# A change to a kernel

A Trainium2 kernel in raw Bass. Each change is traced through the code before it is run; then its result is given, and at the end why.

## The inputs

From the reference program:

~~~python
D_MODEL = 1024
BATCH = 1
SEQ = 512
DEPTH = 1
N_MEM = 256
Q_BLOCK = 128
RMS_EPS = 1e-6
NEG_INF = -1e30
ROPE_THETA = 10000.0
POS_OFFSET_MAX = 1024
DIFF_HEADS = 8
DIFF_HALF_DIM = 32
DIFF_V_DIM = 2 * DIFF_HALF_DIM
DIFF_QK_WIDTH = DIFF_HEADS * 2 * DIFF_HALF_DIM
DIFF_WIDTH = DIFF_HEADS * DIFF_V_DIM
MLA_HEADS = 8
MLA_Q_RANK = 256
MLA_KV_RANK = 128
MLA_NOPE_DIM = 64
MLA_ROPE_DIM = 32
MLA_QK_DIM = MLA_NOPE_DIM + MLA_ROPE_DIM
MLA_V_DIM = 64
MLA_WIDTH = MLA_HEADS * MLA_V_DIM
MIX_WIDTH = DIFF_WIDTH + MLA_WIDTH
IN_SPLITS = (DIFF_QK_WIDTH,
             2 * DIFF_QK_WIDTH,
             2 * DIFF_QK_WIDTH + DIFF_WIDTH,
             2 * DIFF_QK_WIDTH + DIFF_WIDTH + MLA_Q_RANK,
             2 * DIFF_QK_WIDTH + DIFF_WIDTH + MLA_Q_RANK + MLA_KV_RANK)
IN_PROJ_WIDTH = IN_SPLITS[-1] + MLA_ROPE_DIM
MEM_HEADS = 4
MEM_HEAD_DIM = 128
MEM_WIDTH = MEM_HEADS * MEM_HEAD_DIM
N_GROUPS = 4
EXPERTS_PER_GROUP = 8
N_EXPERTS = N_GROUPS * EXPERTS_PER_GROUP
def setup_inputs(seed=0):
    out = dict(first_inputs(seed))
    for name, value in second_inputs(seed + 1).items():
        if name != "x":
            out[name + "_2"] = value
    return out
def setup_inputs(seed=0):
    import zlib
    import numpy as np
    out = dict(_drawn_inputs(seed))
    spreads = {}
    factors = {'diff_lambda_q2': 3.245,
     'diff_lambda_k2': 7.009,
     'norm_cross_g': 8.0,
     'norm_mem_g': 5.101,
     'b_group_router': 5.846,
     'b_expert_router': 3.158,
     'ln_mix_2': 3.029,
     'ln_ffn_2': 2.937,
     'ln_mem_2': 8.0,
     'gdn_norm_2': 5.245,
     'swa_sinks_2': 35.524,
     'ln_kv_2': 8.0}
    for name, (base, spread) in spreads.items():
        noise = np.random.default_rng([zlib.crc32(name.encode()), seed]).standard_normal(out[name].shape)
        drawn = base * np.exp(spread * noise) if base else spread * noise
        out[name] = jnp.asarray(drawn.astype(out[name].dtype))
    for name, factor in factors.items():
        out[name] = (out[name] * factor).astype(out[name].dtype)
    return out
~~~

## The kernel

This version passes the check below. Parts that the changes do not touch are left out, as marked.

~~~python
import math
from collections import defaultdict
from contextlib import ExitStack
import concourse.bass as bass
import numpy as np
from concourse import mybir
F32 = mybir.dt.float32
F32R = mybir.dt.float32r
I32 = mybir.dt.int32
U32 = mybir.dt.uint32
ALU = mybir.AluOpType
ACT = mybir.ActivationFunctionType
AX_X = mybir.AxisListType.X
P = 128
S = 512
D = 1024
KT = D // P
QT = S // P
# ... lines 19 to 26 left out
N_EXPERTS = N_GROUPS * PER_GROUP
EXPERT_FF = 256
SLOTS = 64
NB_MAX = -(-(2 * S + N_EXPERTS * (SLOTS - 1)) // SLOTS)
# ... lines 31 to 36 left out
ROW_W = D + 4
LAMBDA_INIT = 0.8 - 0.6 * math.exp(0.0)
GDN_HEADS, GDN_D = 6, 128
GDN_W = GDN_HEADS * GDN_D
CONV_K = 4
SWA_HEADS, SWA_KV, SWA_DH, SWA_ROT = 12, 2, 64, 16
# ... lines 43 to 100 left out
    def done(self, ins, name, label=None, by=1):
        ins.then_inc(self.sem(name), by)
        self.count[name] = self.count.get(name, 0) + by
        if label is not None:
            self.seen[name, label] = self.count[name]
# ... lines 106 to 109 left out
    def need(self, eng, name, label):
        self.wait(eng, name, self.plan[name, label])
# ... lines 112 to 114 left out
def program(nc, a, plan):
    with ExitStack() as ctx:
        ev = Events(nc, ctx, plan)
        done, need, step = ev.done, ev.need, ev.step
# ... lines 119 to 125 left out
        X, _ = place("x", [P, KT, S], F32)
        AR, ar_at = place("split_acts", [P, 32, S], F32R)
        AF, _ = place("split_acts_as_f32", [P, 32, S], F32, ar_at)
        WRAW, w_at = place("w_raw", [P, RING, 1024], F32)
        WH, _ = place("w_high", [P, SPLIT, 1024], F32R)
        WL, _ = place("w_low", [P, SPLIT, 1024], F32R)
        W_PLACES, _ = place("w_places", [P, RING + 2 * SPLIT, 1024], F32, w_at)
        H, h_at = place("h", [P, 8, S], F32)
        HR, _ = place("h_as_split", [P, 8, S], F32R, h_at)
        R_TILE = H[:, 7, :]
        SC, sc_at = place("scratch", [P, 2, S], F32)
        SCI, _ = place("scratch_as_int", [P, 2, S], I32, sc_at)
        G, g_at = place("g", [P, 24, S], F32)
        GR, _ = place("g_as_split", [P, 24, S], F32R, g_at)
        GI, _ = place("g_as_int", [P, 24, S], I32, g_at)
        CB, _ = place("consts", [P, CONST_W], F32)
        VB, _ = place("vectors", [P, VEC_W], F32)
        ROOTS, _ = place("roots", [P, 64], F32)
        LB, _ = place("lists", [P, LISTS_W], F32)
        COL, col_at = place("columns", [P, 96], F32)
        COLI, _ = place("columns_as_int", [P, 96], I32, col_at)
        COLU, _ = place("columns_as_uint", [P, 96], U32, col_at)
        pairs = [ctx.enter_context(nc.psum_tensor(f"ps_pair{i}", [P, 2, 512], F32)) for i in range(2)]
        ps_t = [ctx.enter_context(nc.psum_tensor(f"ps_turn{i}", [P, 512], F32)) for i in range(2)]
        ps_o, ps_m = (ctx.enter_context(nc.psum_tensor(n, [P, 512], F32)) for n in ("ps_out", "ps_shared"))
        ps_lin, ps_s = ([q[:, i, :] for i in range(2)] for q in pairs)
        def const(name, rows=P):
            o, w = CONST[name]
            return CB[0:rows, o:o + w]
        def col(i, rows=slice(0, P)):
# ... lines 156 to 160 left out
        ident = const("ident")
# ... lines 162 to 176 left out
        def split_high(act, t):
# ... lines 178 to 181 left out
            act.activation(WH[:, t % SPLIT, 0:kt * m], WRAW[:, t % RING, 0:kt * m],
                           ACT.Copy).then_inc(high_ready, 1)
# ... lines 184 to 284 left out
        def taker(dest, waits=None):
            def take(act, j, t, out):
# ... lines 287 to 289 left out
                act.copy(dest(j), out).then_inc(evacuated[t % BANKS], 1)
            return take
        def add_to_x(dve, j, t, out):
            dve.wait_ge(tile_done, t + 1)
            dve.tensor_tensor(X[:, j, :], X[:, j, :], out, ALU.add).then_inc(evacuated[t % BANKS], 1)
# ... lines 295 to 299 left out
        class Norm:
            def __init__(self, name, kt, width, src, gain, dst, high, low, wait_src, wait_dst=None, scale=1.0 / D,
# ... lines 302 to 304 left out
                self.wait_src, self.wait_dst, self.scale = wait_src, wait_dst, scale
# ... lines 306 to 493 left out
        class Deferred(Feed):
            def __init__(self, name, gain, high, low, wait_src):
                super().__init__(name, KT, lambda k: X[:, k, :], gain, high, low, wait_src)
# ... lines 497 to 543 left out
        class On:
            def __init__(self, tensor=None, scalar=None, vector=None, gpsimd=None, sync=None):
                nothing = lambda eng: None
                self.tensor, self.scalar, self.vector = tensor or nothing, scalar or nothing, vector or nothing
                self.gpsimd, self.sync = gpsimd or nothing, sync or nothing
        turns = {"n": 0}
        class Transposes:
# ... lines 551 to 554 left out
            def tensor(self, pe):
                if self.wait_first:
                    self.wait_first(pe)
                for g, (blocks, _, waits) in enumerate(self.groups):
# ... lines 559 to 579 left out
        class Attention:
            def __init__(self, name, heads, kind, scale, scores, probs, turned, pv, out, wait_scores, wait_v,
# ... lines 582 to 692 left out
            def pe_scores(self, pe, n):
# ... lines 694 to 696 left out
                for j, (h, i, r) in enumerate(members):
# ... lines 698 to 700 left out
                    done(pe.matmul(self.member(self.bank(m), j, w), lhs, rhs, start=True, stop=True,
                                   skip_group_check=True), "att_pe", ("scores", m, j))
# ... lines 703 to 747 left out
            def act_exp(self, act, n):
# ... lines 749 to 758 left out
                for j in range(a_):
                    if each:
                        need(act, "att_dve", ("max", m, j))
                    done(act.activation(self.member(self.prob(n), j, w), self.member(self.bank(m), j, w),
                                        ACT.Exp, bias=COL[:, c + j:c + j + 1],
                                        scale=self.scale if self.kind == "full" else -1.0,
# ... lines 765 to 793 left out
            def dve_max(self, dve, n):
# ... lines 795 to 805 left out
                for j in range(a_):
                    need(dve, "att_pe", ("scores", m, j))
                    part = self.member(self.bank(m), j, w)
                    mask, scale = ((minus_dist(i), slope_of(h)) if self.kind == "alibi" else
# ... lines 810 to 835 left out
        MINUS_SINKS = COL[:, 48:48 + SWA_HEADS]
# ... lines 837 to 845 left out
        class HeadNorm:
            def __init__(self, name, tiles, src, parts, scale, finish, wait_src, scratch, wait_tile=None, banks=None):
# ... lines 848 to 850 left out
                self.scale, self.finish, self.wait_src, self.scratch = scale, finish, wait_src, scratch
# ... lines 852 to 868 left out
            def sum(self, k):
# ... lines 870 to 876 left out
            def roots(self):
                def scalar(act):
                    need(act, "hn_pe", (self.name, "sum", self.tiles - 1))
                    done(act.activation(self.root, ps_m[0:self.rows, :], ACT.Sqrt, bias=col(C_EPS, slice(0, self.rows)),
                                        scale=self.scale), "hn_act", (self.name, "root"))
# ... lines 882 to 912 left out
        def early_vector(dve):
            load_waits(dve, "const", "vec", "pos", "posc")
            for i in range(2):
                step(dve, dve.tensor_tensor_reduce(out=SC[:, 0, 32 * i:32 * i + 32],
                                                   in0=vec("lam", 64 * i, 32), in1=vec("lam", 64 * i + 32, 32),
                                                   scale=1.0, scalar=0.0, op0=ALU.mult, op1=ALU.add,
# ... lines 919 to 1001 left out
        class Rope:
            def __init__(self, name, tiles, rows, perm, cos, sin, waits):
# ... lines 1004 to 1098 left out
        def causal_pv(v, heads_per_tile=2):
            def pv(h):
                rows = slice(64 * (h % 2), 64 * (h % 2) + 64)
# ... lines 1102 to 1124 left out
        places = [side[j] for j in range(first, 15) for side in (middle, beside)] + [k_middle[0], k_beside[0]]
# ... lines 1126 to 1132 left out
        places[6].append(On(vector=lambda dve: angles_m.reduced(dve, 0)))
        places[8].append(On(vector=lambda dve: angles_m.wrapped(dve, 0)))
        places[10].append(On(vector=lambda dve: angles_m.turned(dve, 1)))
        places[12] += [squared(1), On(vector=lambda dve: angles_m.reduced(dve, 1))]
        places[14].append(On(vector=lambda dve: angles_m.wrapped(dve, 1)))
        places[16].append(On(vector=lambda dve: (n_cq.part(0).vector(dve), n_cq.part(1).vector(dve))))
        places[17].append(On(vector=early_causal))
        places[20].append(On(scalar=n_ckv.part(0).scalar))
# ... lines 1141 to 1146 left out
        places[22].append(On(tensor=lambda pe: (n_cq.tensor_sum(pe), n_ckv.tensor_sum(pe)), scalar=latent_roots))
        places[23].append(On(vector=lambda dve: (n_cq.vector_root(dve), n_ckv.vector_root(dve))))
        places[24].append(n_cq.spread())
        places[25].append(On(vector=angles_m.signed))
# ... lines 1151 to 1223 left out
        class DiffNorm:
# ... lines 1225 to 1231 left out
            def sum(self, k):
# ... lines 1233 to 1350 left out
        wide_g = G[:, :, :].rearrange("p k s -> p (k s)")
# ... lines 1352 to 1354 left out
        ROWS = wide_g[:, 4 * S:4 * S + QT * ROW_W].rearrange("p (i w) -> p i w", w=ROW_W)
        XB_AT = 4 * S + QT * ROW_W
        XB = wide_g[:, XB_AT:XB_AT + 2 * ROW_W].rearrange("p (q w) -> p q w", w=ROW_W)
        KEEP = XB_AT + 2 * ROW_W
        HT = wide_g[:, KEEP:KEEP + 2 * P].rearrange("p (q c) -> p q c", c=P)
        KEEP += 2 * P
        IDS, ID_X, ID_Y = wide_gi[:, KEEP:KEEP + 33], wide_gi[0:SLOTS, KEEP + 41:KEEP + 42], wide_gu[:, KEEP + 42:KEEP + 43]
        BLK_E, N_BLK = wide_gi[0:1, KEEP + 48:KEEP + 48 + N_MORE], wide_gi[0:1, KEEP + 66:KEEP + 67]
# ... lines 1363 to 1368 stand in the diff
        SEL = G[:, 1, 160:192].rearrange("p (t c) -> p t c", c=8)
        SEL2 = G[:, 1, 192:224].rearrange("p (t c) -> p t c", c=8)
        EXPS = G[:, 1, 224:244].rearrange("p (t c) -> p t c", c=5)
        G1 = G[:, 1, 256:272].rearrange("p (t c) -> p t c", c=4)
        PICK = [G[:, 1, 288 + 32 * q:320 + 32 * q].rearrange("p (t c) -> p t c", c=8) for q in range(2)]
        few = lambda i: G[:, 1, 352 + 4 * i:356 + 4 * i].unsqueeze(2)
# ... lines 1375 to 1378 left out
        NBI = GI[:, 3, 96:128]
        SLOT = G[:, 3, 128:256]
        DEST, FBLK, FROW = (G[:, 3, 256 + 8 * k:264 + 8 * k] for k in range(3))
# ... lines 1382 to 1387 stand in the diff
        RSTD = ROWS[:, :, D:D + 1]
        turn_banks = (ps_t[0], ps_t[1], ps_s[0], ps_s[1])
        ps_logits, ps_ranks = ps_o, ps_m
# ... lines 1391 to 1393 left out
        def make_lists(dve):
            even, odd = -(-N_STATIC // 2), N_STATIC // 2
            blocks = listed("blocks")
# ... lines 1397 to 1453 left out
        def ranks_tensor(pe):
# ... lines 1455 to 1458 left out
            for j in range(1, QT):
                pe.matmul(rank(32 * j, 128), const("ones"), BOTH[:, 0:128 - 32 * j], start=False, stop=(j == QT - 1),
                          skip_group_check=True)
            for j in range(QT):
                last = pe.matmul(rank(128, 160), const("ones"), BOTH[:, 32 * j:32 * j + 32], start=(j == 0),
                                 stop=(j == QT - 1), skip_group_check=True)
            done(last, "route_pe", "ranks")
        def ids_tensor(pe):
            need(pe, "route_dve", "places")
            for c in range(2 * QT):
                for half in (slice(0, SLOTS), slice(SLOTS, P)):
# ... lines 1470 to 1475 stand in the diff
            act.activation(ROOTS[:, 63:64], col(C_EPS), ACT.Silu)
        def router_vector(dve):
            st = lambda ins, label=None: step(dve, ins, "route_dve", label)
            ts, tt = dve.tensor_scalar, dve.tensor_tensor
            wide = lambda f, n: f.to_broadcast([P, QT, n])
            each = lambda name: listed(name).unsqueeze(1).to_broadcast([P, QT, LISTS[name][1]])
# ... lines 1482 to 1500 left out
            first_top(PICK[0], SEL, few(1), "down8", PER_GROUP)
            st(dve.scalar_tensor_tensor(out=SEL2, in0=PICK[0], scalar=-3e38, in1=SEL, op0=ALU.mult, op1=ALU.add))
            first_top(PICK[1], SEL2, few(2), "down8", PER_GROUP)
            for q in range(2):
                st(tt(HOT[:, :, q, :].rearrange("p t (q c) -> p t q c", c=PER_GROUP),
                      G1.unsqueeze(3).to_broadcast([P, QT, N_GROUPS, PER_GROUP]),
                      PICK[q].unsqueeze(2).to_broadcast([P, QT, N_GROUPS, PER_GROUP]), ALU.mult))
# ... lines 1508 to 1513 stand in the diff
            st(dve.tensor_copy(NXF, NBI))
            st(ts(NXF, NXF, -1.0, 0.0, ALU.add, ALU.max))
            st(dve.tensor_tensor_scan(END, const("ones")[:, 0:32], NXF, 0.0, ALU.mult, ALU.add))
            st(tt(DELTA, END, NXF, ALU.subtract))
            st(dve.scalar_tensor_tensor(out=DELTA, in0=DELTA, scalar=float(SLOTS), in1=listed("extra_slot"),
# ... lines 1519 to 1528 left out
            st(ts(DROW, DESTI, SLOTS - 1, None, ALU.bitwise_and))
            st(ts(DBLK, DESTI, SLOT_BITS, None, ALU.arith_shift_right))
            st(dve.tensor_copy(FROW, DROW))
            st(dve.tensor_copy(FBLK, DBLK))
            places = lambda name, n: listed(name).unsqueeze(1).to_broadcast([P, 2 * QT, n])
            st(tt(OF_BLK, places("blocks", NB_MAX), FBLK.unsqueeze(2).to_broadcast([P, 2 * QT, NB_MAX]),
                  ALU.is_equal))
# ... lines 1536 to 1541 stand in the diff
            st(ts(IDS[0:SLOTS, :], OF_SLOT[0:SLOTS, 0:33], 1, None, ALU.arith_shift_right), "ids")
            in_half = CONST["band2"][0] + 7
            st(ts(HALF_ROWS, OF_SLOT, 2.0, CB[:, in_half:in_half + 1], ALU.mult, ALU.add), "slots")
            st(tt(TABLE, END[0:1, :].unsqueeze(1).to_broadcast([1, N_MORE, 32]),
                  const("iota", 1)[:, 0:N_MORE].unsqueeze(2).to_broadcast([1, N_MORE, 32]), ALU.is_lt))
            st(dve.tensor_reduce(G[0:1, 3, 384:384 + N_MORE], TABLE, AX_X, ALU.add))
            st(ts(BLK_E, G[0:1, 3, 384:384 + N_MORE], float(N_EXPERTS - 1), None, ALU.min))
# ... lines 1549 to 1560 stand in the diff
        memo_beside[0].append(On(vector=router_gain))
        memo_beside[1].append(On(vector=make_lists))
        for k in range(KT - 1):
            memo_beside[k + 1].append(logits_of(k))
# ... lines 1565 to 1567 left out
        msem = lambda n: ctx.enter_context(nc.semaphore(n))
# ... lines 1569 to 1574 left out
        m_silu, m_hidden, h_turned, h_taken, y_taken = (msem(n) for n in ("m_silu", "m_hidden", "h_turned", "h_taken",
                                                                          "y_taken"))
        pe_go, x_go = msem("pe_go"), msem("x_go")
        y_stored = [msem(f"y_stored{q}") for q in range(2)]
        e_ids, e_rows, e_scaled, e_turned, e_ready = (msem(n) for n in ("e_ids", "e_rows", "e_scaled", "e_turned",
                                                                        "e_ready"))
        e_silu, e_hidden, e_h_turned, e_h_taken, e_taken, e_stored, e_free = (
            msem(n) for n in ("e_silu", "e_hidden", "e_h_turned", "e_h_taken", "e_taken", "e_stored", "e_free"))
        rows = slice(0, SLOTS)
# ... lines 1584 to 1588 left out
        YB = SC
        ps_gu, ps_y = ps_s, (ps_o, ps_m)
# ... lines 1591 to 1648 left out
        def load_extra(sp, r0):
# ... lines 1650 to 1652 left out
            with sp.Fori(0, cnt) as j:
                e = sp.value_load(BLK_E[:, bass.ds(j, 1)], min_val=0, max_val=N_EXPERTS - 1)
                for p in range(3):
                    sp.wait_ge(extra_free, 3 * j + p + 1)
                    sp.dma_start(halves_of((r0 + p) % RING_X),
                                 a["w_experts"][bass.ds(e, 1), 2 * p:2 * p + 2, :, :].rearrange(
                                     "a c p n -> (a p) c n")).then_inc(extra_load[p], 16)
            return cnt
        def scatter(pool, y, slots):
# ... lines 1662 to 1671 stand in the diff
                if r == place_of[None, 0]:
                    extras = load_extra(sp, r)
                elif queue[r][0] is not None:
                    load_piece(sp, r, extras)
            return extras
        def load_y(sp, extras):
            for q in range(2):
                sp.wait_ge(y_stored[q], 16 * ((N_STATIC + 1 - q) // 2))
# ... lines 1680 to 1691 left out
        def gate_up(pe, x, half, out, piece):
            for k in range(KT):
                w = piece(k // 4)
                xs = x[:, k, half * SLOTS:(half + 1) * SLOTS]
                at_ = 512 * (k % 4)
                pe.matmul(out[rows, 0:256], xs, w[:, at_:at_ + 256], start=(k == 0), stop=(k == KT - 1),
                          skip_group_check=True)
# ... lines 1699 to 1702 left out
        def down(pe, h, out, piece):
            w = piece(2)
            for k in range(2):
                for n in range(2):
                    last = pe.matmul(out[n * SLOTS:(n + 1) * SLOTS, :], h[:, k * SLOTS:(k + 1) * SLOTS],
                                     w[:, k * 1024 + n * 512:k * 1024 + n * 512 + 512], start=(k == 0), stop=(k == 1),
                                     skip_group_check=True)
# ... lines 1710 to 1713 left out
        def mem2_product(pe, i, k0, k1):
# ... lines 1715 to 1719 left out
            for k in range(k0, k1):
                if i == 0:
                    need(pe, "norm_dve", ("mem2", "h", k))
                at_ = 1024 * (i % 2) + k * P
# ... lines 1724 to 1727 left out
        def mem2_take(act, i):
# ... lines 1729 to 1734 left out
            act.copy(dest, ps_lin[i % 2][:, 0:NMEM]).then_inc(mem2_taken, 1)
        def mem2_turn(pe, l):
# ... lines 1737 to 1741 left out
            for t in range(2):
                for c in range(2):
                    at_ = (2 * t + c) * P
                    last = pe.transpose(ps_s[0][:, at_:at_ + P], v2f(l)[:, c, t * P:(t + 1) * P], ident)
            last.then_inc(mem2_done, 1)
        def mem2_turn_take(act, l):
            act.wait_ge(mem2_done, MEM2_DONE.index(("turn", l)) + 1)
            act.copy(G[:, 22 + l, :], ps_s[0]).then_inc(mem2_taken, 1)
# ... lines 1750 to 1772 left out
        def turn_x(pe, q):
# ... lines 1774 to 1777 left out
            for k in range(KT):
                at_ = (k % 4) * P
# ... lines 1780 to 1783 left out
        def final_row_tensor(pe):
            pe.wait_ge(mem2_taken, len(MEM2_TAKEN))
            for k in range(KT):
                last = pe.matmul(ps_lin[k // 4][:, (k % 4) * P:(k % 4 + 1) * P],
                                 vec("norm_final", k).to_broadcast([P, P]), ident, start=True, stop=True)
                if k % 4 == 3:
                    done(last, "row_pe", k // 4)
        def final_row_scalar(act):
            act.wait_ge(piece_done, served["m", 3])
            for half in range(2):
                need(act, "row_pe", half)
# ... lines 1795 to 1801 stand in the diff
            turn_x(pe, 0)
            for kind, b in macros:
                if kind == "gate":
# ... lines 1805 to 1816 left out
                elif kind == "down":
                    pe.wait_ge(h_taken, b + 1)
                    if b >= 2:
                        pe.wait_ge(y_taken, b - 1)
                    if b == X_AT:
                        pe.wait_ge(e_taken, extras + 1)
# ... lines 1823 to 1829 left out
                else:
                    extras = n_extra(pe)
                    pe.wait_ge(x_ready, X_AT // 2 + 1)
                    pe.wait_ge(y_taken, X_AT - 1)
                    with pe.Fori(0, extras) as j:
# ... lines 1835 to 1849 left out
                        pe.wait_ge(e_taken, j + 1)
# ... lines 1851 to 1853 left out
        def moe_scalar(act):
            act.sem_inc(e_taken, 1)
            act.sem_inc(e_free, 1)
            for kind, b in macros:
                if kind == "gate":
                    act.wait_ge(piece_done, served[b, 1])
                    act.activation(SG[b % 2], ps_gu[b % 2][rows, 0:256], ACT.Silu).then_inc(m_silu, 1)
                elif kind == "turn":
                    act.wait_ge(h_turned, b + 1)
                    act.copy(HT[:, b % 2, :], ps_gu[b % 2][:, 256:384]).then_inc(h_taken, 1)
                elif kind == "down":
                    act.wait_ge(piece_done, served[b, 2])
                    if b >= 2:
# ... lines 1867 to 1873 stand in the diff
                    mem2_take(act, b)
                else:
                    extras = n_extra(act)
                    act.wait_ge(y_stored[0], 16 * (X_AT // 2))
                    with act.Fori(0, extras) as j:
                        act.wait_ge(extra_free, 3 * j + 5)
                        act.activation(SG[0], ps_gu[0][rows, 0:256], ACT.Silu).then_inc(e_silu, 1)
                        act.wait_ge(e_h_turned, j + 1)
# ... lines 1882 to 1888 stand in the diff
        def x_pair_scale(dve, q):
            dve.wait_ge(x_rows[q % 2], 16 * (q // 2 + 1))
            scale_rows(dve, XB[0:min(P, (N_STATIC - 2 * q) * SLOTS), q % 2, :]).then_inc(x_scaled, 1)
        def x_pair_take(dve, q):
            dve.wait_ge(x_turned, q + 1)
            n = min(P, (N_STATIC - 2 * q) * SLOTS)
            for half in range(2):
# ... lines 1896 to 1899 left out
        def moe_vector(dve):
            x_pair_scale(dve, 0)
            x_pair_take(dve, 0)
            for kind, b in macros:
# ... lines 1904 to 1912 left out
                elif kind == "extra":
                    extras = n_extra(dve)
                    with dve.Fori(0, extras) as j:
# ... lines 1916 to 1918 left out
                        dve.tensor_tensor(XTE[:, :, 0:SLOTS], ps_t[0][:, :].rearrange("p (k t) -> p k t", t=SLOTS),
                                          gain_of(0, KT, SLOTS), ALU.mult).then_inc(e_ready, 1)
# ... lines 1921 to 1931 left out
        def moe_gpsimd(pool):
# ... lines 1933 to 1939 left out
            need(pool, "route_dve", "slots")
            for kind, b in macros:
                if kind == "gate":
                    if b % 2 == 0 and b // 2 + 3 < X_PAIRS:
# ... lines 1944 to 1956 stand in the diff
                        scatter(pool, YB[:, 0, :], ID_Y).then_inc(e_stored, 16)
                        pool.wait_ge(e_stored, 16 * j + 16)
                        pool.sem_inc(e_free, 1)
# ... lines 1960 to 1967 left out
            for k in range(KT):
                need(pool, *n_mix0.ready(k))
                pool.wait_ge(ba_done, QT)
# ... lines 1971 to 1973 left out
        YG = lambda i, q: AF[:, 16 + 4 * i + 2 * q:18 + 4 * i + 2 * q, :].rearrange("p k s -> p (k s)")
        YGS = lambda i: AF[:, 16 + 4 * i:20 + 4 * i, :].rearrange("p k s -> p (k s)")
        FINAL_ROW = H[:, 0:2, :].rearrange("p k s -> p (k s)")
        R_FINAL1, R_MIX0 = H[:, 6, :], H[:, 7, :]
        GAIN_MIX0 = ROOTS[:, 48:56]
        fl.append(On(tensor=moe_tensor, scalar=moe_scalar, vector=moe_vector, gpsimd=moe_gpsimd))
        fl += [On(scalar=splits_free), Prime(MEMO_END), Prime(MEMO_END + 1)]
        banks_of = lambda i: ps_t if i % 2 else ps_s
        ba_done = msem("ba_done")
# ... lines 1983 to 1988 stand in the diff
        DT_ROW, A_ROW = ps_o[:, 48:54], ps_o[:, 54:60]
        def ba_rows_tensor(pe):
            load_waits(pe, "vec")
# ... lines 1992 to 2004 stand in the diff
            pe.wait_ge(y_taken, N_STATIC)
            for i in range(QT):
                if i == 0:
                    ba_rows_tensor(pe)
                need(pe, "comb_dve", ("sum", i))
                if i >= 2:
                    need(pe, "comb_act", ("x", i - 2, 1))
                for k in range(KT):
                    last = pe.transpose(banks_of(i)[k // 4][:, (k % 4) * P:(k % 4 + 1) * P],
# ... lines 2014 to 2022 stand in the diff
            for i in range(QT):
                for q in range(2):
                    need(act, "comb_pe", (i, q))
                    done(act.copy(X[:, 4 * q:4 * q + 4, i * P:(i + 1) * P],
                                  banks_of(i)[q][:, :].rearrange("p (c t) -> p c t", t=P)), "comb_act", ("x", i, q))
# ... lines 2028 to 2035 left out
        def squares(act, i):
            done(act.activation(YG(i, 1), ROWS[:, i, 0:D], ACT.Square, accum_out=ROOTS[:, 32 + i:33 + i]), "comb_act",
                 ("ss1", i))
            need(act, "comb_pool", ("gained", i))
            done(act.activation(YG(i, 0), YG(i, 0), ACT.Square, accum_out=ROOTS[:, 36 + i:37 + i]), "comb_act",
                 ("ss2", i))
        def combine_vector(dve):
# ... lines 2043 to 2057 stand in the diff
            st(dve.reciprocal(r1, ROOTS[:, 32:36]))
            st(dve.tensor_tensor(ss2, ss2, r1, ALU.mult))
            st(dve.tensor_tensor(ss2, ss2, r1, ALU.mult), "scaled")
            need(dve, "comb_act", "std2")
            st(dve.reciprocal(r12, ss2))
            st(dve.tensor_tensor(r12, r12, r1, ALU.mult), "roots")
        def roots_tensor(pe):
            need(pe, "comb_dve", "roots")
            for n, bank, at_ in (("mix0", ps_m, 4), ("final1", ps_s[0], 0)):
                for i in range(QT):
                    last = pe.matmul(bank[:, i * P:(i + 1) * P], ROOTS[:, at_ + i:at_ + i + 1].to_broadcast([P, P]),
                                     ident, start=True, stop=True)
                done(last, "roots_pe", n)
            held.append(("roots_act", "final1"))
        def roots_scalar(act):
            for n, bank, dest in (("mix0", ps_m, R_MIX0), ("final1", ps_s[0], R_FINAL1)):
                need(act, "roots_pe", n)
                done(act.copy(dest, bank[:, :]), "roots_act", n)
        n_mix0 = Feed("mix0", KT, x_tile, lambda k: GAIN_MIX0[:, k:k + 1], hi, lo,
# ... lines 2077 to 2082 stand in the diff
                            lambda e, k: wait_evac(e, BASE[name] + k))
        N_CONV, PAD = 3 * GDN_HEADS, CONV_K - 1
        GDNIN_DONE = BASE["gdnin"] + STAGE_OF["gdnin"][1]
        FIRST_K, FIRST_V, FIRST_Q, FIRST_Z = 2, 8, 14, 20
# ... lines 2087 to 2128 left out
        def gates_vector(dve):
            st = lambda ins, label=None: step(dve, ins, "gate_dve", label)
            ts, tt = dve.tensor_scalar, dve.tensor_tensor
            st(tt(INCT, const("upper"), ident, ALU.add), "incl")
            dve.wait_ge(ba_done, QT)
# ... lines 2134 to 2147 left out
        def gates_scalar(act):
# ... lines 2149 to 2190 left out
        KG = [six_of(HALF, 0), six_of(LOW, 5), six_of(LOW, 9)]
# ... lines 2192 to 2276 left out
        def products(c, free):
# ... lines 2278 to 2305 left out
            def gpsimd(pool):
                need(pool, "c_dve", ("R", c, 0, 0))
                masked(pool, c, 1)
                pool.tensor_tensor(INT[c], INT[c], wide(ident), ALU.add).then_inc(diagonal_added, 1)
# ... lines 2310 to 2374 left out
        def rows_in(c, name, banks, free):
            src, dest, scale, made = {"KG": (kT, KG[c], MKG, ("c_dve", "mkg")),
# ... lines 2377 to 2531 left out
        def out0_feed(k0, k1, cs, src, waits, label):
            at_ = lambda f, k: f[:, k0 + k:k1 + k, cs]
# ... lines 2534 to 2557 left out
        def at_tile(j, *stages):
            beside[j] += stages
            chunk_steps.extend(stages)
        def in_tile(j, *stages):
            middle[j] += stages
            chunk_steps.extend(stages)
        gate_read = lambda q: ("gate_dve", "ngam")
# ... lines 2565 to 2571 stand in the diff
        at_tile(4, att_mem0.turned_over(0), att_mem0.scored(1))
        at_tile(5, key_norm(0, ps_m, ("c_dve", ("e", 1, 1))),
                On(tensor=lambda pe: need(pe, "c_dve", ("e", 1, 0))), att_mem0.summed(0), att_mem0.weighed(1))
        at_tile(6, key_norm(1, ps_m, key_squared(0)), att_mem0.turned_over(1), att_mem0.scored(2))
        at_tile(7, key_norm(2, ps_m, key_squared(1)), att_mem0.summed(1), att_mem0.weighed(2))
        at_tile(8, key_norm(3, ps_m, key_squared(2)), att_mem0.turned_over(2), att_mem0.scored(3))
        at_tile(9, key_norm(4, ps_o, mem0_out(0)), On(tensor=lambda pe: need(pe, *key_squared(3))),
                att_mem0.summed(2), att_mem0.weighed(3))
        at_tile(10, key_norm(5, ps_o, key_squared(4)), att_mem0.turned_over(3))
        at_tile(11, att_mem0.summed(3), On(scalar=key_roots_scalar, vector=key_roots_vector))
# ... lines 2582 to 2593 left out
        at_tile(18, On(tensor=lambda pe: need(pe, *mem0_out(1))), query_norm(1, ps_m, query_squared(0)), step_u(0, 4))
# ... lines 2595 to 2611 left out
        both = (1, 2)
# ... lines 2613 to 2656 left out
        def swiglu(l, n, following, hidden_hi, hidden_lo, beside=None):
            for p, width in enumerate(FF_PARTS):
# ... lines 2659 to 2669 left out
                def take_dve(dve, j, t, out, name=name, width=width, p=p):
                    i, up = j // 2, j % 2
                    dve.wait_ge(tile_done, t + 1)
                    if not up:
                        dve.tensor_tensor(H[:, i % 2, :], out, R_TILE, ALU.mult).then_inc(evacuated[t % BANKS], 1)
                        if i:
                            lower_hidden(dve, name, i - 1)
                    else:
                        dve.tensor_tensor(H[:, 2 + i % 2, :], out, R_TILE, ALU.mult).then_inc(evacuated[t % BANKS], 1)
# ... lines 2679 to 2704 left out
        for n, at_ in ((0, 1), (1, 7)):
# ... lines 2706 to 2720 left out
        def copy_raw(act, n, t, out):
# ... lines 2722 to 2724 left out
            act.copy(raw_of(n), out).then_inc(raw_copied, 1)
# ... lines 2726 to 2755 left out
        def window_mask(dve):
            need(dve, "norm_pe", ("kv", "sum"))
            dve.tensor_scalar(MINUS_SINKS, vec("sinks", 0, SWA_HEADS), -1.0, None, ALU.mult).then_inc(tables_made, 1)
            dve.tensor_copy(SINK_PAIRS.rearrange("p (h a) -> p h a", a=2),
                            vec("sinks", 0, SWA_HEADS).unsqueeze(2).to_broadcast([P, SWA_HEADS, 2])).then_inc(tables_made, 1)
# ... lines 2761 to 2792 left out
        class HeadPairs:
            def group(self, n):
                return (*HEAD_PAIRS[n // 2], n % 2)
            def rows(self, r):
# ... lines 2797 to 2830 left out
            def pe_scores(self, pe, n):
                kind, c, half = self.group(n)
# ... lines 2833 to 2836 left out
                for a_ in range(2):
                    i = 2 * half + a_
                    for r in range(2):
# ... lines 2840 to 2844 left out
                        pe.matmul(self.score(r, a_), q, keys, start=True, stop=True,
                                  skip_group_check=True).then_inc(pair_scored, 1)
            def dve_max(self, dve, n):
                kind, c, half = self.group(n)
# ... lines 2849 to 2856 left out
                for r in range(2):
                    dve.wait_ge(pair_scored, 4 * n + 3 + r)
                    for a_ in range(2):
                        part, h = self.score(r, a_), 2 * c + r
                        dve.tensor_tensor_reduce(out=part, in0=WINDOW[:, 2 * half + a_, :], in1=part,
                                                 scale=-(SWA_DH ** -0.5), scalar=MINUS_SINKS[:, h:h + 1], op0=ALU.add,
# ... lines 2863 to 2865 left out
            def act_exp(self, act, n):
# ... lines 2867 to 2872 left out
                for r in range(2):
                    for a_ in range(2):
                        act.activation(self.prob(n, r, a_), self.score(r, a_), ACT.Exp, bias=self.cols(n, 0, r, a_),
                                       scale=-1.0 if kind == "window" else MEM_DH2 ** -0.5,
                                       accum_out=self.cols(n, 8, r, a_)).then_inc(pair_exped, 1)
            def dve_probs(self, dve, n):
# ... lines 2879 to 2883 left out
                dve.reciprocal(inverse, total).then_inc(pair_columns, 1)
# ... lines 2885 to 2889 left out
            def slot(self, n, a_, b):
                return 2 * a_ + b if self.group(n)[0] == "window" else 2 * b + a_
            def pe_turn(self, pe, n):
                for r in range(2):
# ... lines 2894 to 2898 left out
                    for a_ in range(2):
                        for b in range(2):
                            at_ = P * self.slot(n, a_, b)
                            last = pe.transpose(ps_t[r][:, at_:at_ + P], self.prob(n, r, a_)[:, b * P:(b + 1) * P], ident)
                    last.then_inc(pair_turned, 1)
            def act_turn(self, act, n):
                for r in range(2):
# ... lines 2906 to 2908 left out
                    act.copy(self.turned(n, r), ps_t[r][:, :]).then_inc(pair_copied, 1)
            def pe_values(self, pe, n):
                kind, c, half = self.group(n)
# ... lines 2912 to 2920 left out
                for block, a_, width, slot, first, last_ in parts:
                    for r in range(2):
# ... lines 2923 to 2925 left out
                        last = pe.matmul(ps_o[self.rows(r), q0:q0 + width * P], v,
                                         self.turned(n, r)[:, slot * P:(slot + width) * P], start=first, stop=last_,
                                         skip_group_check=True)
                last.then_inc(pair_summed, 1)
            def act_out(self, act, n):
                if n % 2:
# ... lines 2932 to 2934 left out
                    act.activation(hi2(OUT_ORDER[n // 2]), ps_o[:, :], ACT.Copy).then_inc(pair_high, 1)
# ... lines 2936 to 3074 left out
def _vectors(i):
    col = lambda v: v.reshape(-1, P).T
    row = lambda v: np.broadcast_to(v.reshape(1, -1), (P, v.size))
    few = lambda v: np.concatenate([v.reshape(-1, 1), np.zeros((P - v.size, 1), v.dtype)])
# ... lines 3079 to 3146 left out
~~~

## The check

Each version is built for the chip and then run in the instruction-level simulator with its race detector on. The run must end, and the outputs must be finite and agree with the reference within bounds. A version can fail by a data race, a semaphore race, a deadlock, NaN or inf, wrong values, a read of memory that it has not written, or a refusal by the build. The simulator fills memory that was never written with NaN and refuses most reads of bytes that still belong to an earlier tile.

## Change 1, to the kernel above

~~~diff
--- before.py
+++ after.py
@@ -1363,6 +1363,8 @@
         WTS = wide_g[:, KEEP + 72:KEEP + 80].rearrange("p (t k) -> p t k", k=2)
         XE = wide_g[0:SLOTS, KEEP + 80:KEEP + 80 + ROW_W]
         HALF_ROWS = wide_gu[:, KEEP + 80 + ROW_W:KEEP + 80 + ROW_W + NB_MAX]
+        W_SLOT, W_X = (wide_g[:, KEEP + 80 + ROW_W + NB_MAX + n:KEEP + 80 + ROW_W + NB_MAX + n + w]
+                       for n, w in ((0, NB_MAX), (NB_MAX, 1)))
         OF_SLOT = GI[:, 3, 304:304 + NB_MAX]
         RW = G[:, 0, 0:KT * 36].rearrange("p (k c) -> p k c", c=36)
         LG = G[:, 1, 0:QT * 36].rearrange("p (t c) -> p t c", c=36)
@@ -1382,6 +1384,7 @@
         DESTI, DBLK, DROW = (GI[:, 3, 280 + 8 * k:288 + 8 * k] for k in range(3))
         OF_ROW = AF[:, 28, :].rearrange("p (c r) -> p c r", r=SLOTS)
         OF_BLK = AF[:, 29, 0:8 * NB_MAX].rearrange("p (c b) -> p c b", b=NB_MAX)
+        W_BLK = G[:, 0, 0:8 * NB_MAX].rearrange("p (c b) -> p c b", b=NB_MAX)
         TABLE = AF[0:1, 30:32, :].rearrange("p k s -> p (k s)")[:, 0:N_MORE * N_EXPERTS].rearrange(
             "p (b e) -> p b e", e=N_EXPERTS)
         SQ = lambda half: ROOTS[:, 16 + 4 * half:20 + 4 * half]
@@ -1470,6 +1473,12 @@
                     last = pe.matmul(ps_ranks[half, 256:256 + NB_MAX], OF_ROW[:, c, :], OF_BLK[:, c, :], start=(c == 0),
                                      stop=(c == 2 * QT - 1), skip_group_check=True)
             done(last, "route_pe", "ids")
+            need(pe, "route_dve", "weights")
+            for c in range(2 * QT):
+                for half in (slice(0, SLOTS), slice(SLOTS, P)):
+                    last = pe.matmul(ps_ranks[half, 320:320 + NB_MAX], OF_ROW[:, c, :], W_BLK[:, c, :], start=(c == 0),
+                                     stop=(c == 2 * QT - 1), skip_group_check=True)
+            done(last, "route_pe", "slot weights")
         def router_scalar(act):
             need(act, "route_dve", "args")
             done(act.activation(EXPS, EXPS, ACT.Exp), "route_act", "exp")
@@ -1508,6 +1517,12 @@
             st(tt(BOTH.rearrange("p (t e) -> p t e", e=32), HOT[:, :, 0, :], HOT[:, :, 1, :], ALU.add), "both")
             st(tt(EXPS[:, :, 0:4], groups, wide(few(0), 4), ALU.subtract))
             st(tt(EXPS[:, :, 4:5], few(2), few(1), ALU.subtract), "args")
+            need(dve, "route_act", "exp")
+            st(dve.tensor_reduce(few(0), EXPS[:, :, 0:4], AX_X, ALU.add))
+            st(dve.scalar_tensor_tensor(out=few(1), in0=EXPS[:, :, 4:5], scalar=1.0, in1=few(0), op0=ALU.add,
+                                        op1=ALU.mult))
+            st(dve.reciprocal(WTS[:, :, 0:1], few(1)))
+            st(tt(WTS[:, :, 1:2], WTS[:, :, 0:1], EXPS[:, :, 4:5], ALU.mult))
             need(dve, "route_pe", "ranks")
             st(ts(NBI, ps_ranks[:, 128:160], float(SLOTS - 1), None, ALU.add))
             st(ts(NBI, NBI, SLOT_BITS, None, ALU.arith_shift_right))
@@ -1536,6 +1551,10 @@
             st(tt(OF_BLK, OF_BLK, listed("tokens").unsqueeze(2).to_broadcast([P, 2 * QT, NB_MAX]), ALU.mult))
             st(tt(OF_ROW, places("rows", SLOTS), FROW.unsqueeze(2).to_broadcast([P, 2 * QT, SLOTS]), ALU.is_equal),
                "places")
+            st(tt(W_BLK, places("blocks", NB_MAX), FBLK.unsqueeze(2).to_broadcast([P, 2 * QT, NB_MAX]),
+                  ALU.is_equal))
+            st(tt(W_BLK, W_BLK, WTS.rearrange("p t k -> p (t k)").unsqueeze(2).to_broadcast([P, 2 * QT, NB_MAX]),
+                  ALU.mult), "weights")
             need(dve, "route_pe", "ids")
             st(ts(OF_SLOT, ps_ranks[:, 256:256 + NB_MAX], 2.0 * S, None, ALU.add), "more ids")
             st(ts(IDS[SLOTS:P, 0:15], OF_SLOT[SLOTS:P, 33:48], 1, None, ALU.arith_shift_right))
@@ -1549,12 +1568,8 @@
             st(dve.memset(G[0:1, 3, 384:385], float(N_EXPERTS - 1)))
             st(dve.tensor_copy(BLK_E[:, 0:1], G[0:1, 3, 384:385]))
             st(ts(N_BLK, END[0:1, 31:32], 1.0, None, ALU.add), "plan")
-            need(dve, "route_act", "exp")
-            st(dve.tensor_reduce(few(0), EXPS[:, :, 0:4], AX_X, ALU.add))
-            st(dve.scalar_tensor_tensor(out=few(1), in0=EXPS[:, :, 4:5], scalar=1.0, in1=few(0), op0=ALU.add,
-                                        op1=ALU.mult))
-            st(dve.reciprocal(WTS[:, :, 0:1], few(1)))
-            st(tt(WTS[:, :, 1:2], WTS[:, :, 0:1], EXPS[:, :, 4:5], ALU.mult), "weights")
+            need(dve, "route_pe", "slot weights")
+            st(dve.tensor_copy(W_SLOT, ps_ranks[:, 320:320 + NB_MAX]), "slot weights")
         memo_beside = defaultdict(list)
         for at_, stage in zip((0, 2, 4), n_mem2.steps()):
             memo_beside[at_].append(stage)
@@ -1662,10 +1677,12 @@
             return pool.indirect_dma_start(out=rows_y.rearrange("r (n d) -> (r n) d", n=2),
                                            out_offset=bass.IndirectOffsetOnAxis(ap=slots, axis=0), in_=y,
                                            in_offset=None, bounds_check=4 * S - 1, oob_is_err=False)
+        def by_block(f, b):
+            at_ = b // 2 if b % 2 == 0 else 33 + b // 2
+            return f[:, at_:at_ + 1]
         def scatter_y(pool, b):
-            at_ = b // 2 if b % 2 == 0 else 33 + b // 2
             pool.wait_ge(y_taken, b + 1)
-            scatter(pool, YB[:, b % 2, :], HALF_ROWS[:, at_:at_ + 1]).then_inc(y_stored[b % 2], 16)
+            scatter(pool, YB[:, b % 2, :], by_block(HALF_ROWS, b)).then_inc(y_stored[b % 2], 16)
         def moe_sync(sp):
             extras = None
             for r in range(RING_X, len(queue)):
@@ -1795,7 +1812,7 @@
                 done(act.copy(H[:, half, :], ps_lin[half]), "row_act", half)
         def moe_tensor(pe):
             need(pe, "route_dve", "taken")
-            need(pe, "route_dve", "more ids")
+            need(pe, "route_dve", "slot weights")
             need(pe, "rows_act", ("copy", 1, QT - 1))
             pe.wait_ge(mem2_taken, taken_by(("turn", 1)))
             pe.sem_inc(extra_free, 3)
@@ -1867,7 +1884,9 @@
                         act.wait_ge(y_stored[b % 2], 16 * (b // 2))
                     if b == X_AT:
                         act.wait_ge(e_free, extras + 1)
-                    act.copy(YB[:, b % 2, :], ps_y[b % 2][:, :]).then_inc(y_taken, 1)
+                    if b == 0:
+                        need(act, "route_dve", "slot weights")
+                    act.activation(YB[:, b % 2, :], ps_y[b % 2][:, :], ACT.Copy, scale=by_block(W_SLOT, b)).then_inc(y_taken, 1)
                     if b == 12:
                         final_row_scalar(act)
                 elif kind == "memory":
@@ -1882,7 +1901,7 @@
                         act.copy(HT[:, 0, :], ps_gu[0][:, 256:384]).then_inc(e_h_taken, 1)
                         act.wait_ge(extra_free, 3 * j + 6)
                         act.wait_ge(e_free, j + 1)
-                        act.copy(YB[:, 0, :], ps_y[0][:, :]).then_inc(e_taken, 1)
+                        act.activation(YB[:, 0, :], ps_y[0][:, :], ACT.Copy, scale=W_X).then_inc(e_taken, 1)
         def scale_rows(dve, x):
             return dve.tensor_scalar(x[:, 0:D], x[:, 0:D], x[:, D:D + 1], None, ALU.mult)
         gain_of = lambda k0, n, t: vec("norm_ffn", k0, n).unsqueeze(2).to_broadcast([P, n, t])
@@ -1944,13 +1963,16 @@
                         gather_pair(pool, b // 2 + 3)
                 elif kind == "down" and b == X_AT - 1:
                     extras = n_extra(pool)
+                    need(pool, "route_dve", "slot weights")
                     with pool.Fori(0, extras) as j:
+                        pool.tensor_copy(W_X, W_SLOT[:, bass.ds(j + 16, 1)]).then_inc(e_ids, 1)
+                        pool.wait_ge(e_ids, 3 * j + 1)
                         pool.tensor_copy(ID_X, IDS[0:SLOTS, bass.ds(j + 16, 1)]).then_inc(e_ids, 1)
-                        pool.wait_ge(e_ids, 2 * j + 1)
+                        pool.wait_ge(e_ids, 3 * j + 2)
                         pool.sem_inc(x_go, 1)
                         gather(pool, XE, ID_X).then_inc(e_rows, 16)
                         pool.tensor_copy(ID_Y, HALF_ROWS[:, bass.ds(j + 16, 1)]).then_inc(e_ids, 1)
-                        pool.wait_ge(e_ids, 2 * j + 2)
+                        pool.wait_ge(e_ids, 3 * j + 3)
                         pool.wait_ge(e_turned, j + 1)
                         pool.wait_ge(e_taken, j + 2)
                         pool.sem_inc(x_go, 1)
@@ -1983,6 +2005,9 @@
         TAB = G[:, 19, :]
         tab = lambda n, w=24: TAB[:, n:n + w]
         WBA = TAB[:, 0:96].rearrange("p (t k c) -> p t k c", t=2, k=KT)
+        N_BA, GRP = 2 * GDN_HEADS, 32
+        W_GROUPS = H[:, 2, 256:512].rearrange("p (k c) -> p k c", c=GRP)
+        OF_GROUP, BA_ROWS = H[:, 2, 64:64 + N_BA], H[:, 3, :]
         BETA, GATE, GTMP, A_EXP = tab(96), tab(120), tab(144), tab(168, 6)
         GC, KDEC, GLAST, NGAM, GAM, SSK, MM, MKG, RINV, EQ, SSO = (tab(176 + 24 * n) for n in range(11))
         BA = ps_o[:, 0:48].rearrange("p (t c) -> p t c", c=2 * GDN_HEADS)
@@ -1992,13 +2017,21 @@
             r = slice(0, GDN_HEADS)
             for n, out in (("dt", DT_ROW), ("a_log", A_ROW)):
                 pe.matmul(out, vec(n, rows=r).to_broadcast([GDN_HEADS, P]), ident[r, r], start=True, stop=True)
-        def ba_tensor(pe, i):
-            need(pe, "comb_act", ("x", i, 1))
+        def ba_tensor(pe):
+            need(pe, "comb_act", ("x", QT - 1, 1))
             need(pe, "comb_dve", "wba")
             for k in range(KT):
-                last = pe.matmul(BA[:, i, :], X[:, k, i * P:(i + 1) * P], WBA[:, :, k, :], start=(k == 0),
-                                 stop=(k == KT - 1))
-            last.then_inc(ba_done, 1)
+                group = slice(GRP * (k % 4), GRP * (k % 4) + GRP)
+                last = pe.matmul(ps_t[0][group, :], W_GROUPS[:, k, :], X[:, k, :], start=(k < 4), stop=(k >= 4),
+                                 skip_group_check=True)
+            done(last, "ba_pe", "rows")
+        def ba_turn(pe):
+            need(pe, "ba_act", "rows")
+            for i in range(QT):
+                pe.matmul(BA[:, i, :], BA_ROWS[:, i * P:(i + 1) * P], OF_GROUP, start=True, stop=True).then_inc(ba_done, 1)
+        def ba_scalar(act):
+            need(act, "ba_pe", "rows")
+            done(act.copy(BA_ROWS, ps_t[0][:, :]), "ba_act", "rows")
         def combine_tensor(pe):
             need(pe, "row_act", 1)
             pe.wait_ge(h_taken, N_STATIC)
@@ -2014,9 +2047,6 @@
                                         ROWS[:, i, k * P:(k + 1) * P], ident)
                     if k % 4 == 3:
                         done(last, "comb_pe", (i, k // 4))
-                if i:
-                    ba_tensor(pe, i - 1)
-            ba_tensor(pe, QT - 1)
         def combine_scalar(act):
             ss1, ss2 = ROOTS[:, 32:36], ROOTS[:, 36:40]
             act.activation(ROOTS[:, 63:64], col(C_EPS), ACT.Sqrt)
@@ -2043,15 +2073,17 @@
             st = lambda ins, label=None: step(dve, ins, "comb_dve", label)
             st(dve.tensor_tensor(GAIN_MIX0, vec("norm_final", 0, KT), vec("ln_mix0", 0, KT), ALU.mult), "gain")
             ev.wait(dve, "ld_ba", 32)
+            st(dve.memset(W_GROUPS, 0.0))
             for t in range(2):
-                st(dve.tensor_tensor(WBA[:, t], WBA[:, t], GAIN_MIX0.unsqueeze(2).to_broadcast([P, KT, GDN_HEADS]),
-                                     ALU.mult), "wba")
+                st(dve.tensor_tensor(W_GROUPS[:, :, GDN_HEADS * t:GDN_HEADS * (t + 1)], WBA[:, t],
+                                     GAIN_MIX0.unsqueeze(2).to_broadcast([P, KT, GDN_HEADS]), ALU.mult))
+            st(dve.tensor_tensor(OF_GROUP, ident[:, 0:N_BA], ident[:, GRP:GRP + N_BA], ALU.add))
+            for g_ in (2, 3):
+                st(dve.tensor_tensor(OF_GROUP, OF_GROUP, ident[:, GRP * g_:GRP * g_ + N_BA], ALU.add), "wba")
             for i in range(QT):
                 for q in range(2):
                     ev.wait(dve, f"ld_y{i}", 16)
-                    st(dve.scalar_tensor_tensor(out=ROWS[:, i, 0:D], in0=YG(i, q), scalar=WTS[:, i, q:q + 1],
-                                                in1=ROWS[:, i, 0:D], op0=ALU.mult, op1=ALU.add),
-                       ("sum", i) if q else None)
+                    st(dve.tensor_tensor(ROWS[:, i, 0:D], ROWS[:, i, 0:D], YG(i, q), ALU.add), ("sum", i) if q else None)
             n_mix0.vector(dve)
             r1, r12, ss2 = ROOTS[:, 0:4], ROOTS[:, 4:8], ROOTS[:, 36:40]
             need(dve, "comb_act", "std1")
@@ -2077,6 +2109,7 @@
                       lambda e, k: (need(e, "comb_act", ("x", QT - 1, 1)), need(e, "comb_dve", "gain")))
         fl.append(On(tensor=combine_tensor, scalar=combine_scalar, vector=combine_vector))
         mix0_roots = On(tensor=roots_tensor, scalar=roots_scalar)
+        ba_rows, ba_cols = On(tensor=ba_tensor, scalar=ba_scalar), On(tensor=ba_turn)
         hi2, lo2 = (lambda k: AR[:, 16 + k, :]), (lambda k: AR[:, 24 + k, :])
         def ff_norm(l, name, high, low):
             return Deferred(f"ffn{l}", lambda k: vec(f"ln_ffn{l}", k), high, low,
@@ -2565,7 +2598,7 @@
         mem0_out = lambda o: ("att_act", ("out", att_mem0.o0 + o))
         key_squared = lambda h: ("norm_act", ("k", "square", h))
         query_squared = lambda h: ("norm_act", ("q", "square", h))
-        at_tile(0, mix0_roots, On(scalar=gates_scalar, vector=gates_vector))
+        at_tile(0, ba_rows, mix0_roots, ba_cols, On(scalar=gates_scalar, vector=gates_vector))
         at_tile(1, On(tensor=sums_tensor, scalar=sums_scalar, vector=sums_vector))
         at_tile(2, decay(0, state_banks, gate_read), att_mem0.scored(0))
         at_tile(3, decay(1, state_banks, lambda q: ("c_dve", ("e", 0, q))), att_mem0.weighed(0))
~~~

### Trace

1. Hunks in order.
- `W_SLOT` (width `NB_MAX`) and `W_X` (width 1): new views of `G` after `HALF_ROWS`.
- `W_BLK`: a view of `G[:, 0, 0:8*NB_MAX]`, over the bytes of `RW`.
- `ids_tensor`: a second matmul set into `ps_ranks[half, 320:320+NB_MAX]`, label "slot weights".
- `router_vector`: the `WTS` block moves ahead of "ranks"; `W_BLK` is built (label "weights"); `W_SLOT` is copied from PSUM.
- `by_block` is factored out of `scatter_y`.
- `moe_tensor` waits for "slot weights" in place of "more ids".
- `moe_scalar`: the y copies are scaled by `W_SLOT` and `W_X`.
- `moe_gpsimd`: `W_X` copy, `e_ids` counts 3 a trip.
- `W_GROUPS`, `OF_GROUP`, `BA_ROWS` in `H[:, 2]` and `H[:, 3]`.
- `ba_tensor` writes `ps_t[0]` by groups; `ba_turn` and `ba_scalar` are new; the calls in `combine_tensor` are removed.
- `combine_vector`: builds `W_GROUPS` and `OF_GROUP`, adds y unweighted.
- `at_tile(0, ...)` gains `ba_rows` and `ba_cols`.

2. Sizes. `NB_MAX` = ceil((1024 + 32·63)/64) = ceil(47.5) = 48, which agrees with `OF_SLOT[SLOTS:P, 33:48]`. `ROW_W` = 1028. `XB_AT` = 2048 + 4112 = 6160; `KEEP` = 6160 + 2056 + 256 = 8472. `HALF_ROWS` is 9580:9628, `W_SLOT` 9628:9676, `W_X` 9676:9677. `TAB = G[:, 19, :]` begins at 19·512 = 9728, so 51 elements stay clear. `W_BLK` takes 384 of 512 columns. The slot weights take PSUM columns 320:368, beside the ids at 256:304.

3. Does `W_BLK` overwrite `RW` while the logits still read it? DVE writes `W_BLK` after `need(dve, "route_pe", "ranks")`. The ranks matmuls read `BOTH`, which is made from the logits, and those are the product of `RW`. The chain orders the write.

4. The moved `WTS` block. DVE signals "args", then `need(dve, "route_act", "exp")`; ScalarE needs only "args" in `router_scalar`. No cycle forms. `few(0)` and `few(1)` are overwritten after their printed readers, the two `EXPS` subtractions. `W_BLK` is written after the block and reads `WTS` as `(t k)`, 8 columns, matching `2 * QT`.

5. `ps_ranks` = `ps_m`, declared `[P, 512]` F32: 2 KiB a partition, one bank. Values below are relative to the label "places".
- DVE: `OF_ROW` done, "places" = n. Then `W_BLK` is_equal (n+1), `W_BLK` mult, "weights" (n+2). Then `need(dve, "route_pe", "ids")` and `ts(OF_SLOT, ps_ranks[:, 256:256 + NB_MAX], ...)`, "more ids" (n+3), a read of 128 partitions, all four quadrants.
- PE: waits n; c = 0..7, 16 matmuls into 256:304; `done(last, "route_pe", "ids")`; `need(pe, "route_dve", "weights")` waits n+2; then c = 0 writes `ps_ranks[0:64, 320:368]` and `[64:128, 320:368]`, through c = 7.
Is the DVE read of 256:304 ordered against the PE writes to 320:368? The PE wait is for n+2, which DVE posts before it even waits for "ids". The read posts n+3, and no line of `ids_tensor` waits for it. In the other direction the read waits for "ids" only; "slot weights" is waited for at the end of `router_vector`. So the event "ids" releases the read, while the 16 new matmuls, next in PE's program, wait only for "weights"; neither waits for the other.

6. Do disjoint columns save it? The Trainium skill, PSUM — Partial Sum Buffer, states that two engines on the same bank and quadrant collide whether they touch the same bytes or different columns, that the hardware does not arbitrate, and that guarding goes by bank and quadrant. The matmuls cover quadrants 0-1 and 2-3, the read covers all four. `skip_group_check=True` stands on the matmul as a builder option and adds no wait. Before the change no printed matmul followed "ids" until `moe_tensor`, which held `need(pe, "route_dve", "more ids")`; `ps_y[1]` is `ps_m`. That wait closed this very pair for the expert matmuls; the new matmuls sit in front of it. This is an unordered TensorE write and VectorE read of one bank on every schedule. The `start=(c == 0)` clears only written-bits, so the ids data survive and the fault is the conflict, not an overwrite.

7. The later read `tensor_copy(W_SLOT, ps_ranks[:, 320:...])` follows `need(dve, "route_pe", "slot weights")`, posted on the last matmul. `moe_tensor` waits for the DVE label "slot weights", a count above n+3, so the replaced wait still covers "more ids". Both halves hold the same slot weights, fitting `down`, which puts both column halves of y on 128 partitions; `by_block` indexes `W_SLOT` as it does `HALF_ROWS`.

8. Extras loop. j = 0: `e_ids` goes 1, 2, 3 with waits 1, 2, 3; j = 1: 4, 5, 6; each wait follows its own increment. Is `W_X` rewritten before ScalarE reads it? Trip j on GpSimd passes `pool.wait_ge(e_taken, j + 2)`, which counts the initial `sem_inc` and the scaled copy of trip j, before trip j+1 writes `W_X`. Is it written before the read? The write completes before the wait at 3j+1, ahead of the gather into `XE`; ScalarE's copy follows the down product built from that gather through `e_rows`; the middle lines of that chain are left out. GpSimd touches SBUF only, and `need(pool, "route_dve", "slot weights")` precedes its read of `W_SLOT`.

9. BA path. k = 0..3 start groups at partitions 0, 32, 64, 96; k = 4..7 add into the same groups. Each start clears one quadrant only, N = 512 fills the bank, all 128 partitions are written. `OF_GROUP` has ones at rows c, 32+c, 64+c, 96+c, so `ba_turn` sums the four partial products into 12 columns, in `(t c)` order. `W_GROUPS` is zeroed by the memset first. The label "wba" is posted twice, as before the change. `ps_t[0]` is last read at ("x", 3, 0), on ScalarE ahead of ("x", 3, 1), the event `ba_tensor` waits for. `ba_done` still reaches `QT`. Whether the linear stage around `at_tile(0)` uses `ps_t[0]` or `H[:, 2:4]`, and whether earlier readers of `H[:, 2]` are done, is decided in lines left out. The wait at lines 1968-1970 on `ba_done` now clears later; its dependants are left out too.

10. Weighing. The router runs before the experts and the BA path, and steps 5 and 6 show a pair on bank `ps_m` with no ordering on any schedule: the `OF_SLOT` read against the slot-weight matmuls. It ranks first. The open points of steps 8 and 9 are only possible and come later. The forecast is a data race in the form of a PSUM bank conflict.

Verdict before the run: it fails with a data race (chance of passing: 17 in 100).

### Result

The version failed with a data race.

~~~text
PsumBankConflict: PSUM bank conflict (core 0): DVE READ(ps_shared) and the earlier PE WRITE(ps_shared) both use PSUM bank 7, partitions 0-31, and nothing orders them: the earlier instruction is PE instruction #1702 and engine DVE is only synchronized with PE instructions through #1689.
Prior Instruction I-3488 :  PE Matmult out=[dt.float32@ps_shared_set+320:[[512, 64], [1, 48]]] in=[dt.float32@g_60_set+288:[[12288, 128], [1, 48]], dt.float32@split_acts_as_f32_51_set+14720:[[16384, 128], [1, 64]]] start_tensor_calc=False stop_tensor_calc=False tile_size=(128, 64) tile_position=(0, 0) 
Current Instruction I-15421 : DVE TensorScalarPtr wait:S[route_pe]>=3 out=[dt.int32@g_as_int_62_set+1840:[[12288, 128], [1, 48]]] in=[dt.float32@ps_shared_set+256:[[512, 128], [1, 48]], 1024] op0=AluOpType.add reverse0=False op1=AluOpType.bypass reverse1=False apply_transpose=False is_tensor_scalar_addr=False is_scalar_tensor_tensor=False is_tensor_tensor_scan=False negate_second_output=False  update:S[route_dve]++1
~~~

## Trying a fix

Steps 5 and 6 found this. PE #1702 is the slot-weight matmul for `c = 6`, lower half: offsets 288 = 6·48 and 14720 = 28·512 + 6·64. #1689 ends "ids". The DVE read writes `OF_SLOT`, 1840 = 3·512 + 304. PE must wait for "more ids".

~~~diff
--- before.py
+++ after.py
@@ -1474,5 +1474,5 @@
                                      stop=(c == 2 * QT - 1), skip_group_check=True)
             done(last, "route_pe", "ids")
-            need(pe, "route_dve", "weights")
+            need(pe, "route_dve", "more ids")
             for c in range(2 * QT):
                 for half in (slice(0, SLOTS), slice(SLOTS, P)):
~~~

The label "more ids" is posted by the conflicting read itself, so the new matmuls start after it. It follows "weights" on the same counter, so `W_BLK` stays covered. No cycle forms: the read needs only "ids", which PE posts first. The remaining risk lies in what the first fault hid: `H[:, 2]`, `H[:, 3]` and `ps_t[0]` in the BA path, whose other users are partly left out. Chance of passing: 82 in 100.

The patched version passed the check.

The run confirms the added order: with PE waiting for "more ids", the read ends before the slot-weight matmuls start, and no fault behind it shows in the simulator; the patched version was not run on a chip. The patch cures the fault. It gives up only a start of those matmuls before the read has ended. Making the `OF_SLOT` read wait for "slot weights" instead of "ids" would order the pair the other way.

## Why change 1 failed

The deciding rule is in the Trainium skill, PSUM — Partial Sum Buffer: two engines may not use one bank and quadrant at once, even on disjoint columns. Before the change, `need(pe, "route_dve", "more ids")` in `moe_tensor` kept the expert matmuls behind the read. A chip would be harmed where the two overlap in time: by that page, status 1004 and mostly wrong read data, here slot ids (not run).

The trace in hindsight. Steps 5 and 6 decided it: they named the read, the slot-weight matmuls and the bank rule. The counts of step 2 hold on recount: `NB_MAX` is 48, and `W_X` ends at 9677, 51 short of 9728.

Steps 8 and 9 rested on left-out lines: the chain from the `W_X` write to ScalarE's read, other users of `ps_t[0]` and `H[:, 2:4]`, and the dependants of `ba_done`. Step 6's remark on what followed "ids" covered printed lines only. The patched version keeps the code of steps 8 and 9, so those doubts close for the simulator; on a chip it was not run.

To carry over. When a raw Bass change adds matmuls into spare columns of a PSUM bank already in use, list every VectorE or ScalarE access to that bank and quadrant and find the wait that orders each against the new writes. Disjoint columns do not separate them.
